# A change to a kernel

A Trainium2 kernel in raw Bass. Each change is traced through the code before it is run; then its result is given, and at the end why.

## The inputs

From the reference program:

~~~python
D_MODEL = 1024
BATCH = 1
SEQ = 1024
DEPTH = 2
DEC_BATCH = 8
DEC_SEQ = 8
PAST_LEN = 2048
PAGE_SIZE = 128
N_A = DEPTH // 2
N_B = DEPTH - N_A
D_RNN = D_MODEL
N_LRU_BLOCKS = 4
LRU_BW = D_RNN // N_LRU_BLOCKS
CONV_W = 4
C_GATE = 8.0
N_HEADS = 16
N_KV_HEADS = 4
HEAD_DIM = 64
GROUP = N_HEADS // N_KV_HEADS
WINDOW = 128
ATTN_BLOCK = WINDOW
N_BUCKETS = 32
MAX_DISTANCE = 128
D_FF = 3 * D_MODEL
FFN_CONV_W = 3
EPS = 1e-6
NEG_INF = -1e30
kernel_name = "yoco_rglru_swa_sink_convffn_step"
~~~

The reference program's inputs, by name, type and shape:

~~~text
x_prompt: float32 [1, 1024, 1024]
x_sample: float32 [8, 8, 1024]
state_lru_h: float32 [1, 8, 1024]
state_lru_conv: float32 [1, 8, 3, 1024]
state_ffn_conv: float32 [2, 8, 2, 3072]
cache_k_win: float32 [8, 128, 4, 64]
cache_v_win: float32 [8, 128, 4, 64]
a_norm: float32 [1, 1024]
a_w_in: float32 [1, 1024, 2048]
a_conv_w: float32 [1, 4, 1024]
a_conv_b: float32 [1, 1024]
a_gate_r_w: float32 [1, 4, 256, 256]
a_gate_r_b: float32 [1, 1024]
a_gate_i_w: float32 [1, 4, 256, 256]
a_gate_i_b: float32 [1, 1024]
a_lambda: float32 [1, 1024]
a_w_out: float32 [1, 1024, 1024]
kv_norm: float32 [1024]
w_kv: float32 [1024, 512]
b_kv: float32 [512]
k_norm: float32 [64]
b_norm: float32 [1, 1024]
w_q: float32 [1, 1024, 1024]
b_q: float32 [1, 1024]
q_norm: float32 [1, 64]
sinks: float32 [1, 16]
w_o: float32 [1, 1024, 1024]
b_o: float32 [1, 1024]
rel_bias: float32 [32, 16]
f_norm: float32 [2, 1024]
f_w_up: float32 [2, 1024, 6144]
f_conv_w: float32 [2, 3, 3072]
f_conv_b: float32 [2, 3072]
f_w_down: float32 [2, 3072, 1024]
~~~

## The kernel

This version passes the check below. Parts that the changes do not touch are left out, as marked.

~~~python
from contextlib import ExitStack
import numpy as np
import concourse.bass as bass
from concourse import mybir
P = 128
F32 = mybir.dt.float32
F32R = mybir.dt.float32r
ACT = mybir.ActivationFunctionType
ALU = mybir.AluOpType
AX_X = mybir.AxisListType.X
ds = bass.ds
D = 1024
SEQ = 1024
DEC_B = 8
DEC_T = 8
NS = DEC_B * DEC_T
T = SEQ + NS
KD = D // P
LRU_BLOCKS = 4
CONV_W = 4
D_FF = 3 * D
FT = D_FF // P
FFN_W = 3
HEADS = 16
KV_HEADS = 4
HD = 64
WIN = 128
# ... lines 28 to 34 left out
CHUNKS = [(0, 384), (384, 384), (768, 320)]
FB = 6
NFB = FT // FB
# ... lines 38 to 41 left out
N_KV = N_F0 + NFB * (FB + KD // 2)
N_Q = N_KV + 2
# ... lines 44 to 46 left out
(C_ANORM, C_CONVW, C_CONVB, C_RB, C_IB, C_LAM, C_KVN, C_BN, C_FN, C_BO, C_BQ, C_BKV, C_SCONV, C_SH) = \
    (0, 1, 5, 6, 7, 8, 9, 10, 11, 13, 14, 15, 16, 40)
NPROW = 48
# ... lines 50 to 52 left out
TB = (T + P - 1) // P
# ... lines 54 to 60 left out
class Tally:
    def __init__(self, eng, sem):
        self.eng, self.sem, self.at = eng, sem, 0
    def mark(self, ins):
        ins.then_inc(self.sem, 1)
        self.at = self.at + 1
    def settle(self):
        self.eng.wait_ge(self.sem, self.at)
def wait(eng, sem, value):
    if not isinstance(value, int) or value > 0:
        eng.wait_ge(sem, value)
def build(nc, A):
    with ExitStack() as ctx:
        def sem(name):
            return ctx.enter_context(nc.semaphore(name))
        base = (nc.sbuf_base + 63) // 64 * 64
        top = [base]
        def at(name, shape, dt, offset):
            return nc.alloc_sbuf_tensor_at(name, shape, dt, offset=offset)
        def take(name, shape, dt):
            offset = top[0]
            top[0] += (int(np.prod(shape[1:])) * 4 + 31) // 32 * 32
            return at(name, shape, dt, offset)
# ... lines 84 to 89 left out
        reg_b = top[0]
# ... lines 91 to 95 left out
        convin = take("convin", [P, 1120], F32)
        y = take("y", [P, T], F32)
        rstd = take("rstd", [P, T], F32)
        t1 = take("t1", [P, T], F32)
        t2 = take("t2", [P, T], F32)
        pcol = take("pcol", [P, KD, NPROW + 4], F32)
# ... lines 102 to 104 left out
        ident = take("ident", [P, P], F32)
        ones = take("ones", [P, P], F32)
        blockones = take("blockones", [P, P], F32)
        epst = take("epst", [P, 1], F32)
        hst = take("hst", [P, 2, 2 * TB], F32)
        qkn = take("qkn", [P, 2], F32)
# ... lines 111 to 116 stand in the diff
        assert top[0] <= nc.sbuf_usable_end, top[0]
        def split_of(big):
            return ([big[:, k, :] for k in range(FB)] + [sc4[:, k, :] for k in range(2)],
                    [big[:, FB + k, :] for k in range(FB)] + [sc4[:, 2 + k, :] for k in range(2)])
        split_a, split_b = split_of(sa), split_of(sb)
        z = at("z", [P, KD, T], F32, reg_b)
        xchi = at("xchi", [P, 2, T], F32R, reg_b + KD * T * 4)
        xclo = at("xclo", [P, 2, T], F32R, reg_b + (KD + 2) * T * 4)
        xcf = at("xcf", [P, 4, T], F32, reg_b + KD * T * 4)
# ... lines 126 to 131 stand in the diff
        vt = at("vt", [P, NB, 256], F32, reg_v)
        bias = at("bias", [P, HEADS, 2 * WIN], F32, reg_x)
        ck = at("ck", [P, DEC_B, 256], F32, reg_x + HEADS * 2 * WIN * 4)
        vp = at("vp", [P, NB - 1, 256], F32, reg_x + HEADS * 2 * WIN * 4)
        kct = at("kct", [P, 2, DEC_B * WIN], F32, reg_x + HEADS * 2 * WIN * 4 + DEC_B * 256 * 4)
# ... lines 137 to 155 left out
        ps = ctx.enter_context(nc.psum_tensor("ps", [P, 8, 512], F32))
        raw_ready = [sem(f"raw_ready{s}") for s in range(2)]
        hi_ready = [sem(f"hi_ready{s}") for s in range(2)]
        lo_ready = [sem(f"lo_ready{s}") for s in range(2)]
        bank_ready = [sem(f"bank_ready{b}") for b in range(6)]
        bank_free = [sem(f"bank_free{b}") for b in range(6)]
        rows_in = [sem(f"rows_in{i}") for i in range(9)]
# ... lines 163 to 169 stand in the diff
        dve_seq = sem("dve_seq")
        pool_seq = sem("pool_seq")
        sq_done = sem("sq_done")
        sq_added = sem("sq_added")
        stat_ready = sem("stat_ready")
        stat_sqrt = sem("stat_sqrt")
        xn_mult = sem("xn_mult")
        xn_hi = sem("xn_hi")
        xn_lo = sem("xn_lo")
        xn_lo_pool = sem("xn_lo_pool")
# ... lines 180 to 255 left out
        def chunk(c):
            return ds(CHUNKS[c][0], CHUNKS[c][1])
        def bank(b, c):
            return ps[:, b, 0:CHUNKS[c][1]]
# ... lines 260 to 273 left out
            return ap.rearrange("p (b c) -> p b c", c=KB)
        def requests(ap):
# ... lines 276 to 296 stand in the diff
        Z_LO_PARTS = 2 * Z_DVE
        Z_HI = 3 * (KD - 2) + 2
        Z_LO = Z_LO_PARTS + 2
        def z_split_by(c, k):
            if c < 2 and k < Z_DVE:
                return z_lo, Z_DVE * c + k + 1
# ... lines 303 to 309 stand in the diff
        def root_buffer(i):
            return rstd if i % 2 else convin
# ... lines 312 to 346 left out
        def job_out(job, bank_no):
# ... lines 348 to 354 left out
            _, tt, h = job
# ... lines 356 to 358 left out
        n_set_act, n_set_dve = (NSET + 1) // 2, NSET // 2
        GROUPS = [(0, 2), (2, 1), (3, 2), (5, 1), (6, 2), (8, 1)]
# ... lines 361 to 364 left out
        def end_out(m):
            q, g = ends[m]
            t0, nt = GROUPS[g]
# ... lines 368 to 440 left out
        def _(eng):
            def token_rows(tt):
                if tt < 8:
                    src, dst = A["x_prompt"][0, tt * P:(tt + 1) * P, :], xrows[:, tt, :]
                else:
                    src, dst = A["x_sample"].rearrange("b t d -> (b t) d"), xrows[0:NS, 8, :]
                eng.dma_start(dst, src).then_inc(rows_in[tt], 16)
# ... lines 448 to 467 left out
            def load(n, s, src, cols):
                if not isinstance(n, int):
                    n = eng.snap(eng.to_reg(n))
                    eng.wait_ge(rows_in[0], 16)
                wait(eng, lo_ready[s], n)
# ... lines 473 to 476 left out
            def gate_load(n, s, w, c):
                if not isinstance(n, int):
                    n = eng.snap(eng.to_reg(n))
                    eng.wait_ge(rows_in[0], 16)
                wait(eng, lo_ready[s], n)
# ... lines 482 to 484 left out
            def conv_loads(c):
                for s in range(2):
                    load(4 * c, s, w_cols(w_in, D + c * 256 + s * P), KD * P)
            def lru_loads(c):
                if not isinstance(c, int):
                    conv_loads(c)
                load(4 * c + 1, 0, w_cols(w_in, c * 256), KD * P)
# ... lines 492 to 503 stand in the diff
                for r, src in ((0, A["f_conv_w"][layer]), (3, A["f_conv_b"][layer:layer + 1, :]),
                               (4, A["state_ffn_conv"][layer].rearrange("b w d -> (b w) d"))):
# ... lines 506 to 626 left out
            for q in range(KD // 2):
# ... lines 628 to 635 left out
                for g in range(3):
                    t0, t1_ = 3 * g, min(3 * g + 3, 8)
# ... lines 638 to 653 left out
        def _(pe):
            pe.wait_ge(const_ready, 4)
            def set_up(first, end):
                for m in range(first, end):
                    job, bk = setup[m], SET_BANK[m]
                    before_m = [i for i in range(m) if SET_BANK[i] == bk]
                    if before_m:
                        pe.wait_ge(tr_act if before_m[-1] % 2 == 0 else tr_dve, before_m[-1] // 2 + 1)
                    if job[0] == "p":
                        pe.wait_ge(prm_in, 16 * N_PRM)
                        for i in range(4):
                            k = 4 * job[1] + i
                            last = pe.transpose(ps[:, bk, i * NPROW:(i + 1) * NPROW], prow[:, k * P:(k + 1) * P],
                                                ident[NS:NS + NPROW, NS:NS + NPROW])
                    elif job[0] == "f":
                        pe.wait_ge(frm_in, 16 * N_FRM)
                        for i in range(12):
                            k = 12 * job[1] + i
                            last = pe.transpose(ps[:, bk, i * NFROW:(i + 1) * NFROW], frow[:, k * P:(k + 1) * P],
                                                ident[0:NFROW, 0:NFROW])
                    else:
                        _, tt, h = job
                        w = P if tt < 8 else NS
                        pe.wait_ge(rows_in[tt], 16)
                        for i in range(4):
                            k = 4 * h + i
                            last = pe.transpose(ps[:, bk, i * w:(i + 1) * w], xrows[0:w, tt, k * P:(k + 1) * P],
                                                ident[0:w, 0:w])
                    last.then_inc(tr_ready, 1)
            def piece(n, s, c, nk, m, before=None, k0=0):
                wait(pe, bank_free[3 * s + c], n)
                out = bank(3 * s + c, c)
                mhi, mlo = m
                for k in range(nk):
                    if before:
                        before(c, k)
                    w = ds((k0 + k) * P, P)
                    pe.matmul(out, whi[s][:, w], mhi[k][:, chunk(c)], start=(k == 0), stop=False)
                    pe.matmul(out, whi[s][:, w], mlo[k][:, chunk(c)], start=False, stop=False)
                    last = pe.matmul(out, wlo[s][:, w], mhi[k][:, chunk(c)], start=False, stop=(k == nk - 1))
                last.then_inc(bank_ready[3 * s + c], 1)
            def unit(n, s, nk, m, before=None, stats_of=None):
                pe.wait_ge(hi_ready[s], n + 1)
                pe.wait_ge(lo_ready[s], n + 1)
# ... lines 698 to 702 left out
            def split_done(p, v=None):
                def before(c, k):
                    if (c, k) == (0, 0):
                        pe.wait_ge(xs_lo, xs_tiles(p) + FB)
                    if k == FB:
                        pe.wait_ge(xs_lo, xs_tiles(p) + FB + 2 * (c + 1))
                    if v is not None and k == 2 and c < 2:
# ... lines 710 to 768 stand in the diff
                unit(4 * c + 1, 0, KD, split_a)
                pe.wait_ge(xc_lo, 2 * c + 2)
                for m in range(2):
                    for s in (1, 0):
                        n = 4 * c + 2 - s
                        pe.wait_ge(hi_ready[s], n + 2)
                        pe.wait_ge(lo_ready[s], n + 2)
# ... lines 776 to 781 left out
            for ks in (range(KD - 2), range(KD - 2, KD)):
                for c in range(3):
                    for s in range(2):
                        if ks[0] == 0:
                            if c == 0:
                                pe.wait_ge(hi_ready[s], N_OUT + 1)
                                pe.wait_ge(lo_ready[s], N_OUT + 1)
# ... lines 789 to 817 left out
            def end_job(m):
# ... lines 819 to 828 left out
                t0, nt = GROUPS[g]
# ... lines 830 to 883 left out
            def place_free(u):
# ... lines 885 to 888 left out
                kind, i, c = turns[m - 2]
# ... lines 890 to 918 left out
            def sides(t, c):
                for kind, i, part in side_jobs(t, c):
                    place_free((kind, i, part))
                    if kind == "h":
                        head_stat(i, part)
                    elif kind == "s":
                        spread(i, part)
                    else:
                        prep_job(i)
            def kv_slots(q):
# ... lines 929 to 938 stand in the diff
                        pe.wait_ge(hi_ready[s], N_KV + 2)
                        pe.wait_ge(lo_ready[s], N_KV + 2)
# ... lines 941 to 947 stand in the diff
                                token_stat(i, part)
                    elif q == 1:
                        pe.wait_ge(hroot, 2)
                        state_job(0, 0)
                        state_job(0, 1)
# ... lines 953 to 959 stand in the diff
                pe.wait_ge(lo_ready[s], n + 1)
                for c in range(3):
                    piece(n, s, c, KD, split_b)
                    sides(t, c)
# ... lines 964 to 1118 left out
        def _(act):
            def set_up(first, end):
                for m in range(first, end, 2):
                    act.wait_ge(tr_ready, m + 1)
                    view, dst = job_out(setup[m], SET_BANK[m])
                    act.activation(dst, view, ACT.Copy).then_inc(tr_act, 1)
            def prep(n, s, cols, phase=""):
                act.wait_ge(raw_ready[s], raw_count_at(n, phase))
                wait(act, bank_ready[3 * s + 2], n)
                act.activation(whi[s][:, 0:cols], raw[s][:, 0:cols], ACT.Copy).then_inc(hi_ready[s], 1)
            def prep_gates(n, s):
                act.wait_ge(raw_ready[s], 16 * (n + 2))
                act.wait_ge(bank_ready[3 * s + 2], n)
                act.activation(whi[s][:, 0:4 * P], raw[s][:, 0:4 * P], ACT.Copy).then_inc(hi_ready[s], 2)
# ... lines 1133 to 1185 stand in the diff
                wait(act, stash_done, stashes)
                for c in range(3):
                    act.wait_ge(bank_ready[3 * s + c], n + 1)
                    lo, w = CHUNKS[c]
# ... lines 1190 to 1194 left out
            def lru_block(c, last):
# ... lines 1196 to 1213 left out
                wait(act, hlast_done, 2 * c)
                wait(act, z_ready, 2 * c)
# ... lines 1216 to 1219 left out
                for m in range(2):
                    for s, col in ((1, C_RB), (0, C_IB)):
                        n, kt = 4 * c + 2 - s + m, 2 * c + m
                        t = gate_tiles(c, m)[1 - s]
                        for ch in range(3):
# ... lines 1225 to 1227 left out
                            act.activation(t[:, chunk(ch)], bank(b, ch), ACT.Sigmoid,
                                           bias=pcol[:, ds(kt, 1), col]).then_inc(bank_free[b], 1)
# ... lines 1230 to 1400 left out
            def sides(t, c):
                for kind, i, part in side_jobs(t, c):
                    if kind == "h":
                        head_root(i, part)
                    elif kind == "p":
                        prep_out(i)
            def biased(m, s):
                act.wait_ge(bank_free[3 * s + 2], N_KV + m + 1)
                bias_s = pcol[:, 2 * m + s, C_BKV:C_BKV + 1]
                if m == 0:
                    act.activation(kf[:, s, KS:KT], kf[:, s, KS:KT], ACT.Identity, bias=bias_s).then_inc(kv_biased, 1)
                    keys = blocks(kf[:, s, 0:KS])[:, :, 1:KB]
                    act.activation(keys, keys, ACT.Identity, bias=bias_s).then_inc(kv_biased, 1)
                else:
                    v = (t1, t2)[s]
                    act.activation(v[:, :], v[:, :], ACT.Identity, bias=bias_s).then_inc(kv_biased, 1)
            act.wait_ge(strip_mm, 1)
            act.activation(strip_sb2[:, :], ps[0:HEADS, 7, 0:FV], ACT.Copy).then_inc(strip_cp, 1)
            for s in range(2):
# ... lines 1420 to 1424 left out
                act.activation(sq[:, 0:SEQ].rearrange("p (b q) -> p b q", b=NB), blocks(kf[:, s, 0:KS])[:, :, 1:KB],
                               ACT.Square).then_inc(hsq, 1)
# ... lines 1427 to 1431 left out
            def first_chunk(k):
# ... lines 1433 to 1435 left out
            def second_chunk(k):
# ... lines 1437 to 1439 left out
                elif k == 3:
                    prep(N_Q, 0, KD * P, "q")
# ... lines 1442 to 1453 stand in the diff
            def query_out(t, c):
                n, b = N_Q + t // 2, 3 * (t % 2) + c
                act.wait_ge(bank_ready[b], n + 1)
                act.activation(qz[:, t, chunk(c)], bank(b, c), ACT.Identity, bias=pcol[:, t, C_BQ:C_BQ + 1])\
                   .then_inc(bank_free[b], 1)
            def query_squares(t):
                act.wait_ge(bank_free[3 * (t % 2) + 2], N_Q + t // 2 + 1)
                if t >= 2:
                    act.wait_ge(hnorm, norms_at(t) + 1)
                act.activation(squares_of(2 + t)[:, 0:T], qz[:, t, :], ACT.Square).then_inc(hsq, 1)
# ... lines 1464 to 1509 left out
            def exps(i):
# ... lines 1511 to 1518 left out
                for j, w in enumerate(rows):
                    ins = act.activation(w, w, ACT.Exp, bias=st[:, 0, j:j + 1], scale=-1.0, accum_out=st[:, 1, j:j + 1])
# ... lines 1521 to 1547 left out
        def _(dve):
            seq = Tally(dve, dve_seq)
            dve.memset(ones[:, :], 1.0 / D).then_inc(const_ready, 1)
            dve.memset(epst[:, :], EPS).then_inc(const_ready, 1)
# ... lines 1552 to 1555 left out
            def set_up(first, end):
                for m in range(first + 1, end, 2):
                    dve.wait_ge(tr_ready, m + 1)
                    view, dst = job_out(setup[m], SET_BANK[m])
                    dve.tensor_copy(dst, view).then_inc(tr_dve, 1)
            def prep(n, s, cols):
                dve.wait_ge(hi_ready[s], n + 1)
                dve.tensor_tensor(wlo[s][:, 0:cols], raw[s][:, 0:cols], whi[s][:, 0:cols].bitcast(F32), ALU.subtract)\
                   .then_inc(lo_ready[s], 1)
            def prep_gates(n, s):
                dve.wait_ge(hi_ready[s], n + 2)
# ... lines 1567 to 1648 stand in the diff
            seq.mark(dve.reciprocal(spt[:, 0, :], spt[:, 0, :]))
            seq.settle()
            seq.mark(dve.tensor_tensor(spt[:, 0, :], spt[:, 0, :], spt[:, 1, :], ALU.mult))
            seq.settle()
            seq.mark(dve.tensor_tensor(spt[:, 1, :], spt[:, 0, :], spt[:, 0, :], ALU.mult))
# ... lines 1654 to 1670 left out
            def conv(taps, hist, w, b, hists, free_banks, n, before):
# ... lines 1672 to 1677 left out
                for i in range(taps):
                    t = taps - 1 - i
                    for o, g, m in ((yp, gp[:, t:t + SEQ], "p"), (ys, gs[:, :, t:t + DEC_T], "s")):
                        if i == 0:
                            ins = dve.tensor_scalar(o, g, w(t), b, ALU.mult, ALU.add)
                        else:
                            ins = dve.scalar_tensor_tensor(o, g, w(t), o, ALU.mult, ALU.add)
# ... lines 1685 to 1774 left out
            def added(n, i, s, c, bias_col):
# ... lines 1776 to 1778 left out
                if bias_col is None:
                    ins = dve.tensor_tensor(xt, bank(b, c), xt, ALU.add)
                else:
                    ins = dve.scalar_tensor_tensor(xt, bank(b, c), pcol[:, ds(2 * i + s, 1), bias_col], xt,
                                                   ALU.add, ALU.add)
                ins.then_inc(bank_free[b], 1)
            def residual(n, i, next_cols, bias_col=None, low=None):
                for s in range(2):
# ... lines 1787 to 1789 left out
                    if low:
                        p, gain, big = low
# ... lines 1792 to 1918 left out
            def token_inverse(i):
                dve.wait_ge(hroot, means_at(i) + 1)
                dve.reciprocal(hst[:, i % 2, :], hst[:, i % 2, :]).then_inc(hinv, 1)
            def spread_norm(i, c):
                dve.wait_ge(hspread, spreads_at(i) + c + 1)
                root = spread_out(i, c)
                if i >= 2:
                    q = qz[:, i - 2, chunk(c)]
                    dve.scalar_tensor_tensor(q, q, qkn[:, 0:1], root, ALU.mult, ALU.mult).then_inc(hnorm, 1)
# ... lines 1928 to 1933 left out
                dve.scalar_tensor_tensor(keys, keys, qkn[:, 1:2], root[:, 0:nb * WIN].rearrange("p (b q) -> p b q", b=nb),
                                         ALU.mult, ALU.mult).then_inc(hnorm, 1)
            def head_norm(i):
                root, q = root_buffer(i), qz[:, i - 2, :]
# ... lines 1938 to 1941 left out
                dve.scalar_tensor_tensor(q, q, qkn[:, 0:1], root[:, 0:T], ALU.mult, ALU.mult).then_inc(hnorm, 1)
            dve.tensor_scalar(qkn[:, 0:1], qkn[:, 0:1], SCALE, None, ALU.mult).then_inc(k_gap, 1)
# ... lines 1944 to 1948 left out
            dve.wait_ge(k_gap, 3)
            dve.wait_ge(hmean, 1)
# ... lines 1951 to 1957 stand in the diff
                for c in range(3):
                    spread_norm(i, c)
            dve.wait_ge(x_saved, 16)
            dve.wait_ge(xn_mult, 24 * 2)
            dve.wait_ge(sink_in, 16 * 17)
            dve.tensor_copy(bias[:, :, WIN - 1:WIN], sinkb[:, :].rearrange("p (h o) -> p h o", o=1)).then_inc(bias_sink, 1)
            for t in range(KD - 1):
# ... lines 1965 to 1967 left out
                if t == KD - 3:
                    dve.wait_ge(prep_cp, N_CK)
                    for a in range(2):
                        ins = dve.memset(kct[:, a, :].rearrange("p (r w) -> p r w", w=WIN)[:, :, 0:1], 0.0)
                    ins.then_inc(cache_gap, 1)
            token_inverse(KD)
            def before_exp(i):
# ... lines 1975 to 1999 left out
                for j, (w, sc, bs) in enumerate(parts):
                    ins = dve.tensor_tensor_reduce(w, sc, bs, -1.0, 3.0e38, ALU.add, ALU.min, st[:, 0, j:j + 1])
# ... lines 2002 to 2055 left out
            def low(k):
                dve.wait_ge(z_hi, Z_HI + k + 1)
                dve.tensor_tensor(split_o[1][k], qz[:, k, :], split_o[0][k].bitcast(F32), ALU.subtract).then_inc(z_lo, 1)
# ... lines 2059 to 2081 left out
        def _(pool):
            seq = Tally(pool, pool_seq)
            seq.mark(pool.memset(ident[:, :], 0.0))
            seq.settle()
            pool.affine_select(out=ident[:, :], in_=ident[:, :], compare_op=ALU.not_equal, fill=1.0, base=0,
                               pattern=[[-1, P]], channel_multiplier=1).then_inc(const_ready, 1)
            def add(v, k, c):
# ... lines 2089 to 2100 stand in the diff
            def sum_squares(v):
                for c in range(3):
                    seq.mark(pool.memset(t2[:, chunk(c)], 0.0))
                seq.settle()
                with pool.Fori(0, KD - 1) as k:
                    for c in range(3):
                        add(v, k, c)
                for c in range(3):
# ... lines 2109 to 2124 stand in the diff
                wait(pool, stash_done, stashes)
                pool.tensor_copy(gs[:, :, 0:hist], src.rearrange("p o (b w) -> p (o b) w", b=DEC_B))\
                    .then_inc(hist_ready, 1)
            def new_state(hist, dst_p, dst_s, b, n):
                gp, gs = sp_view(convin, hist)
# ... lines 2130 to 2133 left out
            def lru_block(c, last):
# ... lines 2135 to 2139 left out
                if last:
                    for ch in range(3):
                        for k in range(Z_DVE if ch < 2 else 0, KD - 2):
                            pool.wait_ge(z_hi, (KD - 2) * ch + k + 1)
                            pool.tensor_tensor(split_a[1][k][:, chunk(ch)], z[:, k, chunk(ch)],
                                               split_a[0][k][:, chunk(ch)].bitcast(F32), ALU.subtract).then_inc(z_lo_pool, 1)
                for m in range(2):
# ... lines 2147 to 2149 left out
                    if not last:
# ... lines 2151 to 2154 left out
                        pool.tensor_tensor(zt, zt, h, ALU.mult).then_inc(z_ready, 1)
                    pool.tensor_copy(lstash[:, ds(kt, 1), 35:36], h[:, SEQ - 1:SEQ].rearrange("p (o t) -> p o t", o=1))
                    pool.tensor_copy(lstash[:, ds(kt, 1), 24:32].rearrange("p o b -> p (o b)"),
                                     requests(h[:, SEQ:T])[:, :, DEC_T - 1]).then_inc(hlast_done, 1)
# ... lines 2159 to 2162 left out
            def ffn(layer):
                base = layer * FT
                with pool.Fori(0, FT) as f:
# ... lines 2166 to 2168 left out
                    gp, _ = sp_view(convin, 2)
                    pool.wait_ge(conv_done, 2 * (KD + g) + 2)
                    pool.tensor_copy(fstash[:, ds(f, 1), 0:2], gp[:, SEQ:SEQ + 2].rearrange("p (o w) -> p o w", o=1))
                    pool.tensor_copy(fstash[:, ds(f, 1), 2:18].rearrange("p o (b w) -> p (o b) w", b=DEC_B),
                                     gs[:, :, DEC_T:]).then_inc(stash_done, 1)
# ... lines 2174 to 2183 stand in the diff
                if i == NB // 2:
                    pool.wait_ge(cv_in, 16)
# ... lines 2186 to 2194 left out
                pool.tensor_tensor(w, w, inv.broadcast_to([P, m, w.shape[2]]), ALU.mult).then_inc(p_ready, 1)
# ... lines 2196 to 2224 left out
    arrays, A = {}, {}
# ... lines 2226 to 2228 left out
        A[name] = nc.dram_tensor(f"in_{name}", a.shape, _mybir.dt.from_np(a.dtype), kind="ExternalInput").ap()
    for name, shape in _OUTS:
        A[name] = nc.dram_tensor(f"out_{name}", shape, _mybir.dt.float32, kind="ExternalOutput").ap()
# ... lines 2232 to 2234 left out
~~~

## The check

Each version is built for the chip and then run in the instruction-level simulator with its race detector on. The run must end, and the outputs must be finite and agree with the reference within bounds. A version can fail by a data race, a semaphore race, a deadlock, NaN or inf, wrong values, a read of memory that it has not written, or a refusal by the build. The simulator fills memory that was never written with NaN and refuses most reads of bytes that still belong to an earlier tile.

## Change 1, to the kernel above

~~~diff
--- before.py
+++ after.py
@@ -111,6 +111,7 @@
         sp = take("sp", [P, 2, KD], F32)
         spt = take("spt", [P, 4, KD], F32)
         h0a = take("h0a", [P, 2, DEC_B], F32)
+        an = take("an", [P, KD], F32)
         sinkb = take("sinkb", [P, HEADS], F32)
         sinks_s = take("sinks_s", [P, KV_HEADS], F32)
         stat = take("stat", [P, 3, 4 * NPB], F32)
@@ -126,6 +127,8 @@
         xrows = at("xrows", [P, 9, D], F32, reg_b)
         prow = xrows[NS:NS + NPROW, 8, :]
         frow = at("frow", [NFROW, D_FF], F32, reg_b + 9 * D * 4)
+        anrow = at("anrow", [KD, P], F32, reg_b + 9 * D * 4 + D_FF * 4)
+        assert 9 * D * 4 + D_FF * 4 + P * 4 <= 2 * FB * T * 4
         qz = at("qz", [P, KD, T], F32, reg_a)
         kf = at("kf", [P, 2, KT], F32, reg_a + KD * T * 4)
         reg_v = reg_a + KD * T * 4 + 2 * KT * 4
@@ -163,7 +166,12 @@
         const_ready = sem("const_ready")
         prm_in = sem("prm_in")
         frm_in = sem("frm_in")
-        sq_dve = sem("sq_dve")
+        an_in = sem("an_in")
+        an_tr = sem("an_tr")
+        an_ready = sem("an_ready")
+        in_root = sem("in_root")
+        in_inv = sem("in_inv")
+        in_spread = sem("in_spread")
         tr_ready = sem("tr_ready")
         tr_act = sem("tr_act")
         tr_dve = sem("tr_dve")
@@ -276,21 +284,19 @@
             return ap.rearrange("p (b t) -> p b t", b=DEC_B)
         def w_cols(w, col):
             return w.rearrange("(k p) n -> p k n", p=P)[:, :, ds(col, P)]
-        setup = [("x", tt, half) for tt in range(3) for half in range(2)]
-        setup += [("x", tt, half) for tt in range(3, 6) for half in range(2)]
-        setup += [("p", half) for half in range(2)]
-        setup += [("x", tt, half) for tt in range(6, 9) for half in range(2)]
-        setup += [("f", half) for half in range(2)]
-        SET_BANK = [0, 1, 2, 3, 4, 5] + [0, 1, 2, 3, 4, 5] + [0, 1] + [2, 1, 4, 5, 2, 1] + [6, 7]
-        SET_END = [6, 14, 20]
-        SQ_ACT = [4, 6, 6]
+        setup = [("x", tt, half) for tt in range(9) for half in range(2)]
+        setup += [(kind, half) for kind in "pf" for half in range(2)]
+        SET_BANK = [0, 1, 2, 3, 4, 5] + [1, 2, 4, 5, 1, 2] + [1, 4, 2, 5, 2, 5] + [7, 7, 6, 7]
+        SET_END = [6, 12, 18]
         NSET = len(setup)
+        in_sums = hst[:, 0, 0:9]
+        N_ROWS = 9
         def sq_base(v):
-            return 0 if v == 0 else 24 * v - 24 + sum(SQ_ACT)
+            return N_ROWS + 24 * (v - 1)
+        def roots_base(v):
+            return 3 * (v - 1)
         def lo_base(u):
-            return 0 if u == 0 else 3 * KD + 3 * KD // 2 * (u - 1)
-        def lo_base_pool(u):
-            return 3 * KD // 2 * (u - 1)
+            return 3 * KD // 2 * u
         def xs_tiles(p):
             return 12 * p
         Z_DVE = 3
@@ -303,7 +309,7 @@
             return z_lo_pool, (KD - 2 - Z_DVE) * c + k + 1 - (Z_DVE if c < 2 else 0)
         def norm_buffer(u, i):
             w = CHUNKS[i // KD][1]
-            if u == 0 or i % 4 < 2:
+            if i % 4 < 2:
                 return y[:, ds((i % 2) * 384, w)]
             return convin[:, ds(8 + (i % 2) * 384, w)]
         BY_TOKEN = (0, 1, KD, KD + 1)
@@ -492,12 +498,13 @@
                 gate_load(4 * c + 1, 1, A["a_gate_r_w"], c)
                 gate_load(4 * c + 2, 0, A["a_gate_i_w"], c)
                 load(4 * c + 3, 1, w_cols(w_in, c * 256 + P), KD * P)
-            for tt in range(6):
+            for tt in range(3):
+                token_rows(tt)
+            eng.dma_start(anrow[:, :], A["a_norm"].rearrange("o (k p) -> (o k) p", p=P)).then_inc(an_in, 16)
+            conv_loads(0)
+            for tt in range(3, 9):
                 token_rows(tt)
             parameter_rows()
-            conv_loads(0)
-            for tt in range(6, 9):
-                token_rows(tt)
             count = 0
             for layer in range(2):
                 o = 20 * layer
@@ -710,59 +717,70 @@
                         stats(v, c + 1)
                 return before
             def stats(v, c):
-                if v == 0:
-                    pe.wait_ge(sq_added, sum(SQ_ACT[:c + 1]))
-                    pe.wait_ge(sq_dve, c + 1)
-                else:
-                    pe.wait_ge(sq_added, sq_base(v) + 22 + c)
+                pe.wait_ge(sq_added, sq_base(v) + 22 + c)
                 if c == 2:
-                    pe.wait_ge(stat_sqrt, 3 * v + 1)
-                out = bank(6 + c % 2, c)
-                last = pe.matmul(out, ones[:, :], t2[:, chunk(c)], start=True, stop=(v > 0))
-                if v == 0:
-                    last = pe.matmul(out, ones[:, :], convin[:, ds(384, CHUNKS[c][1])], start=False, stop=True)
-                last.then_inc(stat_ready, 1)
-            def first_pair(n, m, u, v, slots=None, ready=None):
+                    pe.wait_ge(stat_sqrt, roots_base(v) + 1)
+                pe.matmul(bank(6 + c % 2, c), ones[:, :], t2[:, chunk(c)], start=True, stop=True).then_inc(stat_ready, 1)
+            def first_pair(n, m, u, slots=None, ready=None):
                 ready = ready or normed(u)
-                def first_piece(c, k):
-                    if (c, k) == (0, KD - 2):
-                        stats(0, 1)
-                    if (c, k) == (1, KD // 2):
-                        stats(0, 2)
-                    ready(c, k)
                 for c in range(3):
                     for s in range(2):
                         if c == 0:
                             pe.wait_ge(hi_ready[s], n + 1)
                             pe.wait_ge(lo_ready[s], n + 1)
-                        piece(n, s, c, KD, m, None if s else first_piece if v == 0 and c < 2 else ready)
+                        piece(n, s, c, KD, m, None if s else ready)
                         if slots:
                             slots(2 * c + s)
-                        if (v, c, s) == (0, 0, 0):
-                            set_up(SET_END[1], SET_END[2])
-                        elif (v, c, s) == (0, 0, 1):
-                            pe.wait_ge(tr_act, SET_END[2] // 2)
-                            pe.wait_ge(tr_dve, SET_END[2] // 2)
-                        elif (v, c, s) == (0, 1, 1):
-                            pe.wait_ge(stat_sqrt, 3)
-                            set_up(SET_END[2], NSET)
             def normed(u):
                 def before(c, k):
-                    if k % 2 == 0 and u == 0:
-                        pe.wait_ge(xn_lo, 8 * c + k + 2)
-                    elif k % 2 == 0:
-                        pe.wait_ge(xn_lo, lo_base(u) + 4 * c + k // 2 + 1)
-                        pe.wait_ge(xn_lo_pool, lo_base_pool(u) + 4 * c + k // 2 + 1)
+                    pe.wait_ge(xn_lo if k % 2 == 0 else xn_lo_pool, lo_base(u) + 4 * c + k // 2 + 1)
                 return before
-            set_up(0, SET_END[1] - 2)
-            stats(0, 0)
-            set_up(SET_END[1] - 2, SET_END[1])
-            pe.wait_ge(tr_act, SET_END[1] // 2)
-            pe.wait_ge(tr_dve, SET_END[1] // 2)
+            def root_spread(c):
+                pe.wait_ge(in_inv, c + 1)
+                if c == 1:
+                    pe.wait_ge(an_ready, 1)
+                elif c == 2:
+                    pe.wait_ge(xn_mult, KD)
+                for tt in range(3 * c, 3 * c + 3):
+                    w = P if tt < 8 else NS
+                    last = pe.matmul(ps[:, 6 + c % 2, (tt - 3 * c) * P:(tt - 3 * c) * P + w],
+                                     in_sums[0:w, tt:tt + 1].broadcast_to([w, P]), ident[0:w, 0:w], start=True, stop=True)
+                last.then_inc(in_spread, 1)
+            def first_products():
+                set_up(0, SET_END[0])
+                pe.wait_ge(an_in, 16)
+                pe.transpose(ps[:, 7, 0:KD], anrow[:, :], ident[0:KD, 0:KD]).then_inc(an_tr, 1)
+                root_spread(0)
+                set_up(SET_END[0], SET_END[1])
+                for c in range(3):
+                    for s in range(2):
+                        if c == 0:
+                            pe.wait_ge(hi_ready[s], 1)
+                            pe.wait_ge(lo_ready[s], 1)
+                        if s == 0:
+                            pe.wait_ge(tr_act, SET_END[c] // 2 + (c == 1))
+                            pe.wait_ge(tr_dve, SET_END[c] // 2 + (c == 1))
+                        def ready(c, k):
+                            if (c, k) == (1, KD - 2):
+                                root_spread(2)
+                            normed(0)(c, k)
+                        piece(0, s, c, KD, split_a, None if s else ready)
+                        if (c, s) == (0, 0):
+                            root_spread(1)
+                            set_up(SET_END[1], SET_END[2] - 2)
+                        elif (c, s) == (0, 1):
+                            set_up(SET_END[2] - 2, SET_END[2])
+                        elif (c, s) == (1, 1):
+                            pe.wait_ge(xn_mult, 2 * KD)
+                            set_up(SET_END[2], SET_END[2] + 1)
+                        elif (c, s) == (2, 0):
+                            set_up(SET_END[2] + 1, SET_END[2] + 2)
+                pe.wait_ge(xn_mult, 3 * KD)
+                set_up(SET_END[2] + 2, NSET)
             xc_split = ([xchi[:, k, :] for k in range(2)], [xclo[:, k, :] for k in range(2)])
             def lru_block(c, first=False):
                 if first:
-                    first_pair(0, split_a, 0, 0)
+                    first_products()
                 else:
                     for s in range(2):
                         unit(4 * c, s, KD, split_a)
@@ -929,10 +947,10 @@
                 if q == 3:
                     pe.wait_ge(strip_in, 32)
                     pe.wait_ge(strip_one, 1)
-                    pe.wait_ge(stat_sqrt, 8)
+                    pe.wait_ge(stat_sqrt, roots_base(2) + 2)
                     pe.matmul(ps[0:HEADS, 7, 0:FV], strip_in_sb[:, FV:FV + HEADS], strip_in_sb[:, 0:FV], start=True,
                               stop=True).then_inc(strip_mm, 1)
-            first_pair(N_KV, split_b, None, 2, kv_slots, split_done(1, 2))
+            first_pair(N_KV, split_b, None, kv_slots, split_done(1, 2))
             for c in range(3):
                 for s in range(2):
                     if c == 0:
@@ -941,7 +959,7 @@
                     piece(N_KV + 1, s, c, KD, split_b)
                     q = 2 * c + s
                     if q == 0:
-                        pe.wait_ge(stat_sqrt, 9)
+                        pe.wait_ge(stat_sqrt, roots_base(2) + 3)
                         pe.wait_ge(strip_cp, 1)
                         for i in range(2):
                             for part in range(3):
@@ -953,7 +971,7 @@
                     elif q >= 3:
                         state_job(0, 2 * (q - 2))
                         state_job(0, 2 * (q - 2) + 1)
-            first_pair(N_Q, split_b, 1, None, lambda q: sides(q % 2, q // 2))
+            first_pair(N_Q, split_b, 1, lambda q: sides(q % 2, q // 2))
             for t in range(2, KD - 1):
                 n, s = N_Q + t // 2, t % 2
                 pe.wait_ge(hi_ready[s], n + 1)
@@ -1133,53 +1151,62 @@
             act.wait_ge(const_ready, 4)
             def apart():
                 act.wait_ge(const_ready, 4)
-            def square(v, k, c):
-                act.wait_ge(sq_added, sq_base(v) + 3 * k + c - 2)
-                act.activation(t1[:, chunk(c)], x[:, k, chunk(c)], ACT.Square).then_inc(sq_done, 1)
             def root(v, c):
-                act.wait_ge(stat_ready, 3 * v + c + 1)
+                act.wait_ge(stat_ready, roots_base(v) + c + 1)
                 act.activation(rstd[:, chunk(c)], bank(6 + c % 2, c), ACT.Sqrt, bias=epst[:, 0:1])\
                    .then_inc(stat_sqrt, 1)
-            def norm_hi(u, v, chunks, m, between=None):
+            def norm_hi(u, chunks, m, between=None):
                 for c in chunks:
                     for k in range(KD):
                         act.wait_ge(xn_mult, 24 * u + 8 * c + k + 1)
                         act.activation(m[0][k][:, chunk(c)], norm_buffer(u, 8 * c + k), ACT.Copy).then_inc(xn_hi, 1)
                         if between:
                             between(k)
-                        if k == (3 if v else 5) and c < 2 and v is not None and (v, c) != (0, 0):
-                            root(v, c + 1)
-                if u > 0 and chunks[-1] == 2:
+                if chunks[-1] == 2:
                     act.wait_ge(xn_lo, lo_base(u + 1))
-                    act.wait_ge(xn_lo_pool, lo_base_pool(u + 1))
-            def squares_in(c, ks):
-                act.wait_ge(tr_act, SET_END[c] // 2)
-                act.wait_ge(tr_dve, SET_END[c] // 2)
-                for k in ks:
-                    i = sum(SQ_ACT[:c]) + k
-                    wait(act, sq_added, i - 1 if i >= 2 else 0)
-                    act.activation(t1[:, ds((i % 2) * 384, CHUNKS[c][1])], x[:, k, chunk(c)], ACT.Square)\
-                       .then_inc(sq_done, 1)
-            set_up(0, SET_END[0])
-            squares_in(0, range(SQ_ACT[0]))
-            set_up(SET_END[0], SET_END[1] - 2)
-            root(0, 0)
-            set_up(SET_END[1] - 2, SET_END[1])
+                    act.wait_ge(xn_lo_pool, lo_base(u + 1))
+            def row_squares(tt):
+                w = P if tt < 8 else NS
+                wait(act, sq_done, tt)
+                act.wait_ge(rows_in[tt], 16)
+                act.activation(t1[0:w, 0:D], xrows[0:w, tt, :], ACT.Square, accum_out=in_sums[0:w, tt:tt + 1]).then_inc(sq_done, 1)
+            def row_roots(c):
+                for tt in range(3 * c, 3 * c + 3):
+                    act.wait_ge(sq_done, tt + 1)
+                for w, t0, t1_ in ((P, 3 * c, min(3 * c + 3, 8)), (NS, 8, 9))[:2 if c == 2 else 1]:
+                    act.activation(in_sums[0:w, t0:t1_], in_sums[0:w, t0:t1_], ACT.Sqrt, scale=1.0 / D,
+                                   bias=epst[0:w, 0:1]).then_inc(in_root, 1)
+            act.activation(spt[:, 0, 0:1], epst[:, 0:1], ACT.Sqrt)
+            row_squares(0)
+            set_up(0, 1)
+            row_squares(1)
+            set_up(2, 3)
+            row_squares(2)
+            row_roots(0)
+            set_up(4, 5)
+            prep(0, 0, KD * P)
             def first_chunk_in(k):
-                if k == 0:
-                    prep(0, 0, KD * P)
-                if k < SQ_ACT[1]:
-                    squares_in(1, [k])
-                if k == SQ_ACT[1]:
+                if k in (1, 3, 5):
+                    row_squares((k - 1) // 2 + 3)
+                elif k in (2, 4, 6):
+                    set_up(SET_END[0] + k - 2, SET_END[0] + k - 1)
+                if k == 6:
+                    row_roots(1)
+                elif k == 7:
                     prep(0, 1, KD * P)
-                    root(0, 1)
-            norm_hi(0, 0, [0], split_a, first_chunk_in)
-            set_up(SET_END[1], SET_END[2])
-            norm_hi(0, 0, [1], split_a, lambda k: squares_in(2, range(SQ_ACT[2])) if k == 3 else None)
-            norm_hi(0, 0, [2], split_a)
-            set_up(SET_END[2], NSET)
+            def second_chunk_in(k):
+                if k in (0, 2, 4):
+                    row_squares(k // 2 + 6)
+                elif k in (1, 3, 5):
+                    set_up(SET_END[1] + k - 1, SET_END[1] + k)
+                if k == 4:
+                    row_roots(2)
+            norm_hi(0, [0], split_a, first_chunk_in)
+            norm_hi(0, [1], split_a, second_chunk_in)
+            norm_hi(0, [2], split_a, lambda k: set_up(SET_END[2], SET_END[2] + 1) if k == 3 else None)
             act.wait_ge(sp_ready, 1)
             act.activation(spt[:, 1, :], spt[:, 0, :], ACT.Exp, scale=-1.0).then_inc(sp_exp, 1)
+            set_up(SET_END[2] + 2, NSET)
             def evac_conv(s, n, hist, convs, stashes):
                 gp, gs = sp_view(convin, hist)
                 wait(act, conv_done, convs)
@@ -1442,12 +1469,12 @@
                 elif k == 5:
                     state_copy(0, 4)
                     state_copy(0, 5)
-            norm_hi(1, None, [0], split_b, first_chunk)
-            norm_hi(1, None, [1], split_b, second_chunk)
+            norm_hi(1, [0], split_b, first_chunk)
+            norm_hi(1, [1], split_b, second_chunk)
             prep(N_Q, 1, KD * P, "q")
             state_copy(0, 6)
             state_copy(0, 7)
-            norm_hi(1, None, [2], split_b)
+            norm_hi(1, [2], split_b)
             for s in range(2):
                 biased(1, s)
             act.wait_ge(states_out, 16 * 6)
@@ -1567,82 +1594,72 @@
                 dve.tensor_tensor(wlo[s][:, 0:4 * P], raw[s][:, 0:4 * P], whi[s][:, 0:4 * P].bitcast(F32), ALU.subtract)\
                    .then_inc(lo_ready[s], 2)
             def recip(v, c):
-                dve.wait_ge(stat_sqrt, 3 * v + c + 1)
+                dve.wait_ge(stat_sqrt, roots_base(v) + c + 1)
                 seq.mark(dve.reciprocal(rstd[:, chunk(c)], rstd[:, chunk(c)]))
-            def norm(u, gain, v, chunks, m, between=None):
-                if len(chunks) > 1:
-                    for c in chunks:
-                        norm(u, gain, v, [c], m, between)
-                    return
-                if v and chunks[0] > 0:
-                    recip(v, chunks[0])
-                c = chunks[0]
+            def norm(u, c, m, times, between=None):
                 for j in range(KD + 1):
                     i = 8 * c + j
                     if j < KD:
-                        if j == 0 and v is not None:
-                            seq.settle()
-                        if u == 0 and i >= 2:
-                            dve.wait_ge(xn_lo, i - 1)
-                        elif u > 0 and i >= 4 and i % 2 == 0:
-                            dve.wait_ge(xn_lo, lo_base(u) + i // 2 - 1)
-                        elif u > 0 and i >= 4:
-                            dve.wait_ge(xn_lo_pool, lo_base_pool(u) + i // 2 - 1)
-                        dve.scalar_tensor_tensor(norm_buffer(u, i), x[:, j, chunk(c)],
-                                                 pcol[:, j, gain:gain + 1], rstd[:, chunk(c)], ALU.mult, ALU.mult)\
-                           .then_inc(xn_mult, 1)
+                        if i >= 4:
+                            dve.wait_ge(xn_lo if i % 2 == 0 else xn_lo_pool, lo_base(u) + i // 2 - 1)
+                        times(j, norm_buffer(u, i)).then_inc(xn_mult, 1)
                     if j >= 1:
                         k = j - 1
-                        if u == 0 or k % 2 == 0:
+                        if k % 2 == 0:
                             dve.wait_ge(xn_mult, 24 * u + i)
                             dve.wait_ge(xn_hi, 24 * u + i)
                             dve.tensor_tensor(m[1][k][:, chunk(c)], norm_buffer(u, i - 1),
                                               m[0][k][:, chunk(c)].bitcast(F32), ALU.subtract).then_inc(xn_lo, 1)
                         if between:
                             between(k)
-            def squares_in(c):
+            def norm_in(c, between):
+                dve.wait_ge(in_spread, c + 1)
                 dve.wait_ge(tr_act, SET_END[c] // 2)
                 dve.wait_ge(tr_dve, SET_END[c] // 2)
-                wait(dve, stat_ready, c)
-                w = CHUNKS[c][1]
-                part, total = convin[:, 0:w], convin[:, 384:384 + w]
-                for k in range(SQ_ACT[c], KD):
-                    seq.mark(dve.tensor_tensor(part if k > SQ_ACT[c] else total, x[:, k, chunk(c)], x[:, k, chunk(c)], ALU.mult))
-                    seq.settle()
-                    if k > SQ_ACT[c]:
-                        ins = dve.tensor_tensor(total, total, part, ALU.add)
-                        if k < KD - 1:
-                            seq.mark(ins)
-                            seq.settle()
-                        else:
-                            ins.then_inc(sq_dve, 1)
+                def times(j, out):
+                    return dve.scalar_tensor_tensor(out, x[:, j, chunk(c)], an[:, j:j + 1], bank(6 + c % 2, c),
+                                                    ALU.mult, ALU.mult)
+                norm(0, c, split_a, times, between)
+            def row_inverse(c):
+                dve.wait_ge(in_root, c + 1 + (c == 2))
+                if c < 2:
+                    dve.reciprocal(in_sums[:, 3 * c:3 * c + 3], in_sums[:, 3 * c:3 * c + 3]).then_inc(in_inv, 1)
+                    return
+                dve.reciprocal(in_sums[:, 6:8], in_sums[:, 6:8])
+                dve.reciprocal(in_sums[0:NS, 8:9], in_sums[0:NS, 8:9]).then_inc(in_inv, 1)
             set_up(0, SET_END[0])
-            squares_in(0)
-            set_up(SET_END[0], SET_END[1])
-            recip(0, 0)
+            dve.wait_ge(an_tr, 1)
+            dve.tensor_copy(an[:, :], ps[:, 7, 0:KD]).then_inc(an_ready, 1)
+            row_inverse(0)
+            dve.wait_ge(an_ready, 1)
             def first_chunk_in(k):
                 if k == 0:
                     prep(0, 0, KD * P)
-                elif k == 2:
-                    squares_in(1)
-                elif k == KD - 1:
+                elif k in (3, 4, 5):
+                    set_up(SET_END[0] + 2 * (k - 3), SET_END[0] + 2 * (k - 3) + 2)
+                elif k == 7:
+                    row_inverse(1)
                     prep(0, 1, KD * P)
-            dve.wait_ge(tr_act, SET_END[1] // 2)
-            dve.wait_ge(tr_dve, SET_END[1] // 2)
-            norm(0, C_ANORM, 0, [0], split_a, first_chunk_in)
-            recip(0, 1)
-            set_up(SET_END[1], SET_END[2])
-            norm(0, C_ANORM, 0, [1], split_a, lambda k: squares_in(2) if k == 3 else None)
-            recip(0, 2)
-            norm(0, C_ANORM, 0, [2], split_a)
-            set_up(SET_END[2], NSET)
-            dve.wait_ge(sq_dve, 3)
+            def second_chunk_in(k):
+                if k in (1, 3, 6):
+                    set_up(SET_END[1] + 2 * (k // 2 - k // 6), SET_END[1] + 2 * (k // 2 - k // 6) + 2)
+                elif k == 5:
+                    row_inverse(2)
+            norm_in(0, first_chunk_in)
+            norm_in(1, second_chunk_in)
+            norm_in(2, None)
+            set_up(SET_END[2], SET_END[2] + 2)
+            dve.wait_ge(xn_lo, lo_base(1))
+            dve.wait_ge(xn_lo_pool, lo_base(1))
             seq.mark(dve.memset(convin[:, 0:CONV_W - 1], 0.0))
+            dve.wait_ge(tr_act, SET_END[2] // 2 + 1)
+            dve.wait_ge(tr_dve, SET_END[2] // 2 + 1)
             lam = pcol[:, :, C_LAM]
             seq.mark(dve.tensor_scalar(spt[:, 2, :], lam, -1.0, 0.0, ALU.mult, ALU.max))
             seq.mark(dve.tensor_scalar(spt[:, 3, :], lam, 0.0, None, ALU.max))
             seq.settle()
             dve.tensor_tensor(spt[:, 0, :], spt[:, 2, :], spt[:, 3, :], ALU.add).then_inc(sp_ready, 1)
+            set_up(SET_END[2] + 2, NSET)
             dve.wait_ge(sp_exp, 1)
             seq.mark(dve.tensor_scalar(spt[:, 0, :], spt[:, 1, :], 2.0, None, ALU.add))
             seq.settle()
@@ -1951,7 +1968,10 @@
             for c in range(3):
                 for s in range(2):
                     kv_out(1, s, c)
-                norm(1, C_BN, None, [c], split_b, lambda k: prep(N_Q, 0, KD * P) if (c, k) == (1, 4) else None)
+                norm(1, c, split_b,
+                     lambda j, out: dve.scalar_tensor_tensor(out, x[:, j, chunk(c)], pcol[:, j, C_BN:C_BN + 1],
+                                                             rstd[:, chunk(c)], ALU.mult, ALU.mult),
+                     lambda k: prep(N_Q, 0, KD * P) if (c, k) == (1, 4) else None)
                 if c == 1:
                     prep(N_Q, 1, KD * P)
             for i in range(2):
@@ -2089,12 +2109,12 @@
                 pool.wait_ge(sq_done, sq_base(v) + 3 * k + c + 1)
                 pool.wait_ge(sq_added, sq_base(v) + 3 * k + c - 2)
                 pool.tensor_tensor(t2[:, chunk(c)], t2[:, chunk(c)], t1[:, chunk(c)], ALU.add).then_inc(sq_added, 1)
-            def norm_lo(u, c):
+            def norm_lo(u, c, m):
                 for k in range(1, KD, 2):
                     pool.wait_ge(xn_mult, 24 * u + 8 * c + k + 1)
                     pool.wait_ge(xn_hi, 24 * u + 8 * c + k + 1)
-                    pool.tensor_tensor(split_b[1][k][:, chunk(c)], norm_buffer(u, 8 * c + k),
-                                       split_b[0][k][:, chunk(c)].bitcast(F32), ALU.subtract).then_inc(xn_lo_pool, 1)
+                    pool.tensor_tensor(m[1][k][:, chunk(c)], norm_buffer(u, 8 * c + k),
+                                       m[0][k][:, chunk(c)].bitcast(F32), ALU.subtract).then_inc(xn_lo_pool, 1)
             def bias_table():
                 pool.dma_start(strip_in_sb[0:BUCKETS, FV:FV + HEADS], A["rel_bias"]).then_inc(strip_in, 16)
                 pool.dma_start(strip_in_sb[:, 0:FV], A["onehot"]).then_inc(strip_in, 16)
@@ -2109,16 +2129,12 @@
                     add(v, KD - 1, c)
                 if v == 2:
                     bias_table()
-            for i, (c, k) in enumerate((c, k) for c in range(3) for k in range(SQ_ACT[c])):
-                t = t1[:, ds((i % 2) * 384, CHUNKS[c][1])]
-                pool.wait_ge(sq_done, i + 1)
-                if k == 0:
-                    pool.tensor_copy(t2[:, chunk(c)], t).then_inc(sq_added, 1)
-                else:
-                    pool.wait_ge(sq_added, i)
-                    pool.tensor_tensor(t2[:, chunk(c)], t2[:, chunk(c)], t, ALU.add).then_inc(sq_added, 1)
-            pool.wait_ge(tr_act, n_set_act)
-            pool.wait_ge(tr_dve, n_set_dve)
+            for c in range(3):
+                norm_lo(0, c, split_a)
+            pool.wait_ge(sq_done, N_ROWS)
+            pool.memset(t2[:, 0:1], 0.0).then_inc(sq_added, N_ROWS)
+            pool.wait_ge(tr_act, SET_END[2] // 2 + 1)
+            pool.wait_ge(tr_dve, SET_END[2] // 2 + 1)
             def history(hist, src, convs, stashes):
                 _, gs = sp_view(convin, hist)
                 wait(pool, conv_done, convs)
@@ -2174,10 +2190,12 @@
             pool.wait_ge(z_ready, KD)
             pool.wait_ge(hlast_done, KD)
             sum_squares(1)
+            pool.wait_ge(tr_act, n_set_act)
+            pool.wait_ge(tr_dve, n_set_dve)
             ffn(0)
             sum_squares(2)
             for c in range(3):
-                norm_lo(1, c)
+                norm_lo(1, c, split_b)
             pool.wait_ge(prep_tr, N_CK)
             pool.memset(vp[:, :, :], 0.0).then_inc(vp_zero, 1)
             for i in range(NSTEP):
~~~

### Trace

1. Hunks in order.
- `an` ([P, KD], 32 B per partition) is added.
- `anrow` is added at reg_b + 9·D·4 + D_FF·4, with an assert.
- `sq_dve` goes; `an_in`, `an_tr`, `an_ready`, `in_root`, `in_inv`, `in_spread` come.
- The `setup` order, `SET_BANK`, `SET_END`, `in_sums`, `sq_base`, `roots_base`, `lo_base` and `norm_buffer` change.
- DMA order changes: rows 0-2, `anrow`, `conv_loads(0)`, rows 3-8, parameters.
- PE: `stats`, `first_pair`, `normed`, `root_spread`, `first_products`; banks 0-7. The `stat_sqrt` waits 8 and 9 become `roots_base(2)` sums.
- ACT: `square` and `squares_in` go; `row_squares`, `row_roots` come; `norm_hi` loses v.
- DVE: `norm` takes `times`; `norm_in`, `row_inverse` come; squares go.
- Pool: `norm_lo` takes m and also runs for u=0; the waits on `tr_*` split in two.

2. Placement. `anrow` ends at 36864 + 12288 + 512 = 49664, below 2·6·1088·4 = 52224. `frow` occupies 36864 to 49152, so the two are disjoint. Growth in `take` is 32 bytes and the total cannot be formed. Later z, `xchi` and `xclo` overlay this area. DVE runs `set_up(SET_END[2] + 2, NSET)` before conv, which waits `tr_ready` 22, hence after the last frow transpose. PE issues job 21 before the next unit, and the Trainium skill's TensorE page has matmuls complete in program order, so that unit's `bank_ready` also follows the transposes.

3. Setup ownership. There are 18 x jobs and 4 parameter jobs; SET_BANK has 6+6+6+4 = 22 entries. ACT takes 0,2,4; then k=2,4,6 give 6,8,10; second chunk k=1,3,5 give 12,14,16; then 18; then 20. DVE takes 1,3,5; k=3,4,5 give 7,9,11; second chunk k=1,3,6 give offsets 0,2,4, so 13,15,17; then 19; then 21. Each job is copied once, in order.

4. Do setup writes hit banks of products? Before piece c=0 (banks 0 and 3), the waits are 3/3: job 0 is ACT's first, job 3 DVE's second. Jobs 6-11 use banks 1,2,4,5,1,2 and 12-17 use 1,4,2,5,2,5, never 0 or 3. Before c=1, the waits are 6+1 = 7; bank 1's last job 12 is ACT's 7th, bank 4's last job 13 is DVE's 7th. Before c=2, 9/9 covers 16 and 17 on banks 2 and 5. Closed.

5. Banks 6 and 7. The `anrow` transpose writes bank 7 and DVE copies it, raising `an_ready`. `root_spread(0)` writes bank 6; `root_spread(1)` writes bank 7 after `an_ready` 1. `root_spread(2)` rewrites bank 6 after `xn_mult` 8, the last chunk-0 read. Job 18 takes bank 7 after `xn_mult` 16. Job 19 waits `tr_act` 18//2+1 = 10. Job 20 on bank 6 follows `xn_mult` 24; job 21 waits `tr_dve` 10. No overlap is left.

6. Is `root_spread` right in value? lhsT is a [w,1] column broadcast to [w,128] and the moving operand is ident, so out[m,n] = in_sums[n]. The last chunk has offsets 0, 128 and 256+64 = 320 columns, matching CHUNKS[2]. Three `start=True` matmuls share the bank; the PSUM page says `first_mm` clears bits and not data, and nothing accumulates, so earlier columns survive.

7. Sums. `row_squares(tt)` waits `sq_done` tt and writes t1[0:w,0:1024] (T is 1088) and one column of in_sums. `row_roots(c)` waits up to 3c+3; c=2 splits into columns 6:8 on 128 partitions and column 8 on 64. `in_root` reaches 1, 2, 4, and `row_inverse` waits 1, 2, 4. The first reciprocal at c=2 carries no increment. Can PE read 6:8 too early? The next reciprocal on the same strict FIFO queue raises `in_inv`; the engine's DRAIN note has the next op start once the pipe is empty, unless not held. Both operands start at partition 0 in SBUF, so the held rule does not apply here. The reciprocals still execute one after the other, and the passing kernel relies on one trailing increment for the paired `kct` memsets and the two `lstash` copies. A small residual doubt remains; the bytes written are disjoint.

8. Norm buffers, u=0. i=4 waits `xn_lo` 1, the reader of i=0; i=5 waits `xn_lo_pool` 1, the reader of i=1; i=23 waits Pool 10, the reader of i=19. Those readers waited `xn_hi`, so the ACT copy is covered. Buffers lie in y[0:768] and convin[8:776]. Totals are 12 and 12 = `lo_base(1)`, and u=1 starts from 12 on both semaphores.

9. Is there a cycle? DVE `row_inverse(1)` at k=7 needs ACT k=6, which needs `xn_mult` 7, issued by j=6. ACT's job 10 needs PE m=10, which waits `tr_act` 4, given at ACT k=2. PE m=11 needs `tr_dve` 4, given at DVE k=3. PE `root_spread(1)` needs `in_inv` 2 only. Jobs 16 and 17 need `tr_act` 8 and `tr_dve` 8, given at second-chunk k=3. `root_spread(2)` at PE (1,6) needs `in_inv` 3 from DVE k=5, which needs ACT k=4 with `row_squares(8)`. ACT third chunk k=3 needs job 18, after pieces of chunk 1 only. DVE job 19 needs piece (2,0), whose splits all precede it. DVE raises `sp_ready` without needing ACT's job 20. No cycle is found.

10. Reuse after the norm. DVE waits both lo semaphores at 12 before `memset(convin[:, 0:CONV_W - 1])`. ACT waits both at the end of `norm_hi` before evacuating into convin. Pool's history region lies past column 1024, beyond 776. `lam` is read after `tr_act` 10 and `tr_dve` 10, covering p jobs 18 and 19. ACT reads pcol after `sp_ready`, which follows these. The f columns serve ffn, where Pool waits 11 and 11 first and later raises `hist_ready`.

11. Semaphore bases. Pool waits `sq_done` 9 and adds 9 to `sq_added`, so sq_base(1) = 9. The last add gives base+22+c, as `stats` asks. roots_base(1) = 0 and roots_base(2) = 3, so the old 8 and 9 become 5 and 6, consistent with three fewer roots.

12. ACT's warm-up writes spt[:, 0, 0:1] from epst after `const_ready` 4; DVE overwrites it after later ACT marks (`tr_act` 10). `times` has x in SBUF, a scalar `an` in SBUF and one PSUM tensor, which is legal. `an` is read by DVE after its own `an_ready` wait.

13. Removed names: `square`, `lo_base_pool` and `sq_dve` have no use left in the printed lines. The squares for v=1 and 2 on ACT are left out, so a call there cannot be checked.

14. Weighing. No fault follows from printed lines. The riskiest new access is the rewrite of bank 6 by `root_spread(2)` while chunk 1 is being normed; `pe.wait_ge(xn_mult, KD)` closes it. The remaining doubts are the single increment on the paired reciprocals and the unseen uses of removed helpers. The forecast is that the version passes.

Verdict before the run: it passes the check (chance of passing: 82 in 100).

### Result

The version passed the check.

## Why change 1 passed

A near version failed with a data race:

~~~text
PsumBankConflict: PSUM bank conflict (core 0): PE WRITE(ps) and the earlier Activation READ(ps) both use PSUM bank 1, partitions 0-31, and nothing orders them: the earlier instruction is Activation instruction #38 and engine PE is only synchronized with Activation instructions through #36.
Prior Instruction I-7595 : ACT Activation wait:S[tr_ready]>=15 out=[dt.float32@x_49_set+896:[[8704, 128], [1088, 4], [1, 128]]] in=[dt.float32@ps_set+512:[[4096, 128], [1, 512]], 0, 1, 0] func=ActivationFunctionType.Copy  update:S[tr_act]++1
[cut]
~~~

From that version to this one (the hunks that bear on the fault; 2 others are left out):

~~~diff
--- before.py
+++ after.py
@@ -287,5 +287,5 @@
         setup = [("x", tt, half) for tt in range(9) for half in range(2)]
         setup += [(kind, half) for kind in "pf" for half in range(2)]
-        SET_BANK = [0, 1, 2, 3, 4, 5] + [1, 2, 4, 5, 1, 2] + [4, 5, 1, 2, 4, 5] + [7, 7, 6, 7]
+        SET_BANK = [0, 1, 2, 3, 4, 5] + [1, 2, 4, 5, 1, 2] + [1, 4, 2, 5, 2, 5] + [7, 7, 6, 7]
         SET_END = [6, 12, 18]
         NSET = len(setup)
@@ -759,6 +759,6 @@
                             pe.wait_ge(lo_ready[s], 1)
                         if s == 0:
-                            pe.wait_ge(tr_act, SET_END[c] // 2)
-                            pe.wait_ge(tr_dve, SET_END[c] // 2)
+                            pe.wait_ge(tr_act, SET_END[c] // 2 + (c == 1))
+                            pe.wait_ge(tr_dve, SET_END[c] // 2 + (c == 1))
                         def ready(c, k):
                             if (c, k) == (1, KD - 2):
@@ -768,5 +768,7 @@
                         if (c, s) == (0, 0):
                             root_spread(1)
-                            set_up(SET_END[1], SET_END[2])
+                            set_up(SET_END[1], SET_END[2] - 2)
+                        elif (c, s) == (0, 1):
+                            set_up(SET_END[2] - 2, SET_END[2])
                         elif (c, s) == (1, 1):
                             pe.wait_ge(xn_mult, 2 * KD)
~~~

The fragile place is the handover of banks 1 and 4 from setup copies to the chunk 1 products, `piece(0, s, 1, ...)`.

In the near version jobs 12-17 used banks `[4, 5, 1, 2, 4, 5]`, so job 14 used bank 1. The message's `tr_ready>=15`, `ps_set+512` and x offset 896 (7·128) all fit job 14, `("x", 7, 0)`, ACT's eighth copy. PE waited only `SET_END[c] // 2`, which is 6. Its own setup wait for job 16 on bank 4 needed `tr_act` 7, from job 12. That likely explains synchronization through #36 but not #38. The PE write is likely the first matmul of `piece(0, 0, 1, ...)`; the message does not name it.

Now jobs 12-17 use `[1, 4, 2, 5, 2, 5]`. Bank 1 ends with job 12 (ACT's seventh copy) and bank 4 with job 13 (DVE's seventh), and `SET_END[c] // 2 + (c == 1)` waits for 7 and 7. Banks 2 and 5 end with jobs 16 and 17, covered by 9 and 9 before chunk 2. Raising the wait alone to 7 would not cover job 14 in the old bank order.

The deciding rule is in the message, and the PSUM page agrees: two engines on one bank and quadrant must be ordered.

The trace in hindsight. The forecast was right. Step 4 decided it: it recounted banks 1 and 4 as ending with jobs 12 and 13, covered by 7 and 7. Step 9 has one slip: `root_spread(1)` needs `an_ready` 1 as well as `in_inv` 2, but DVE issues that copy before `row_inverse(0)`, so no cycle follows. No other false step was found. Step 7 is muddled rather than false in its counts: the Vector page lets an op that is not held start before the pipe empties, so DRAIN does not close the doubt about the reciprocal without an increment. The pass settles it for the checker only; the chip is not run. Step 10's "history region lies past column 1024" rests on the left-out body of `sp_view`. Step 13 openly left ACT's later squares unchecked; the pass settles that those, and the history writes, satisfy the checker.

To carry over. When setup copies borrow PSUM banks that later products write, find for each bank its last borrowing job and that job's place in its copier's count, and check that the product's wait reaches it.
